# A change to a kernel

A Trainium2 kernel in Tile. Each change is traced through the code before it is run; then its result is given, and at the end why.

## The inputs

From the reference program:

~~~python
D_MODEL = 2048
BATCH = 1
SEQ = 512
DEPTH = 1
DEC_BATCH = 1
DEC_SEQ = 64
PAST_LEN = 512
CHUNK = 64
N_HEADS = 8
HEAD_DIM = 128
ATTN_W = N_HEADS * HEAD_DIM
CONV_GROUPS = 8
CONV_CH = D_MODEL - ATTN_W
CONV_WIDTH = 3
IN_COLS = 3 * ATTN_W + 3 * CONV_CH
D_FF = ((8 * D_MODEL + 3 * 256 - 1) // (3 * 256)) * 256
QBLOCK = 128
EPS = 1e-6
kernel_name = "stick_breaking_shortconv_hybrid_stream_step"
_drawn_inputs = setup_inputs
def setup_inputs(seed: int = 0) -> dict:
    key = jax.random.key(seed)
    ks = jax.random.split(key, 20)
    f32 = jnp.float32
    nrm = lambda k, shape, s: jax.random.normal(k, shape, f32) * s
    return {
        "x_prompt": nrm(ks[0], (BATCH, SEQ, D_MODEL), 1.0),
        "x_sample": nrm(ks[1], (DEC_BATCH, DEC_SEQ, D_MODEL), 1.0),
        "cache_k": nrm(ks[2], (DEPTH, DEC_BATCH, PAST_LEN, N_HEADS, HEAD_DIM), 1.0),
        "cache_v": nrm(ks[3], (DEPTH, DEC_BATCH, PAST_LEN, N_HEADS, HEAD_DIM), 1.0),
        "state_conv": nrm(ks[4], (DEPTH, DEC_BATCH, CONV_WIDTH - 1, CONV_CH), 1.0),
        "g_norm1": 1.0 + nrm(ks[5], (DEPTH, D_MODEL), 0.01),
        "w_in": nrm(ks[6], (DEPTH, D_MODEL, IN_COLS), D_MODEL ** -0.5),
        "g_q": 1.0 + nrm(ks[7], (DEPTH, HEAD_DIM), 0.01),
        "g_k": 1.0 + nrm(ks[8], (DEPTH, HEAD_DIM), 0.01),
        "conv_w": nrm(ks[9], (DEPTH, CONV_WIDTH, CONV_CH), CONV_WIDTH ** -0.5),
        "g_attn_out": 1.0 + nrm(ks[10], (DEPTH, ATTN_W), 0.01),
        "g_conv_out": 1.0 + nrm(ks[11], (DEPTH, CONV_CH), 0.01),
        "w_out": nrm(ks[12], (DEPTH, D_MODEL, D_MODEL), D_MODEL ** -0.5),
        "g_norm2": 1.0 + nrm(ks[13], (DEPTH, D_MODEL), 0.01),
        "w_gate": nrm(ks[14], (DEPTH, D_MODEL, D_FF), D_MODEL ** -0.5),
        "w_up": nrm(ks[15], (DEPTH, D_MODEL, D_FF), D_MODEL ** -0.5),
        "w_down": nrm(ks[16], (DEPTH, D_FF, D_MODEL), D_FF ** -0.5),
    }
def setup_inputs(seed=0):
    import zlib
    import numpy as np
    out = dict(_drawn_inputs(seed))
    spreads = {}
    factors = {'g_norm1': 3.739,
     'g_q': 8.0,
     'g_k': 5.404,
     'g_attn_out': 47.129,
     'g_conv_out': 43.536,
     'g_norm2': 31.593,
     'state_conv': 3.977}
    for name, (base, spread) in spreads.items():
        noise = np.random.default_rng([zlib.crc32(name.encode()), seed]).standard_normal(out[name].shape)
        drawn = base * np.exp(spread * noise) if base else spread * noise
        out[name] = __import__('jax').numpy.asarray(drawn.astype(out[name].dtype))
    for name, factor in factors.items():
        out[name] = (out[name] * factor).astype(out[name].dtype)
    return out
~~~

## The kernel

This version passes the check below. Parts that the changes do not touch are left out, as marked.

~~~python
import heapq
import math
from contextlib import ExitStack
import concourse.bass as bass
import concourse.tile as tile
from concourse import mybir
from concourse.masks import make_identity
from concourse._compat import with_exitstack
F32 = mybir.dt.float32
F32R = mybir.dt.float32r
AF = mybir.ActivationFunctionType
ALU = mybir.AluOpType
PSUM = bass.MemoryType.PSUM
P = 128
TP = 512
TS = 64
T = TP + TS
HALF = T // 2
HALVES = ((0, HALF), (HALF, T))
D = 2048
KD = D // P
NH = 8
AW = NH * P
NG = 8
CW = NG * P
FF = 5632
NFF = FF // P
# ... lines 28 to 31 left out
NP = KD // 2
NFP = NFF // 2
DC = D // 256
SLOTS = 7
FORMS = 7
# ... lines 37 to 53 left out
class Pipeline:
    def __init__(self):
        self.now, self.seq, self.heap = 0, 0, []
    def spawn(self, gen, delay=0):
        self.seq += 1
        heapq.heappush(self.heap, (self.now + delay, self.seq, gen))
# ... lines 60 to 66 left out
    def tick(self):
        self.now += 1
        self.run_due()
    def flush(self):
        while self.heap:
            self.now = max(self.now, self.heap[0][0])
            self.run_due()
# ... lines 74 to 80 left out
):
    nc = tc.nc
    mm = nc.tensor.matmul
    xp, xs = x_prompt[0], x_sample[0]
    ck, cv = cache_k[0, 0], cache_v[0, 0]
    w_in, w_out, w_gate, w_up, w_down = w_in[0], w_out[0], w_gate[0], w_up[0], w_down[0]
# ... lines 87 to 90 left out
    const = ctx.enter_context(tc.tile_pool(name="const", bufs=1, side="left"))
    wpool = ctx.enter_context(tc.tile_pool(name="wpool", bufs=2, side="left"))
    rpool = ctx.enter_context(tc.tile_pool(name="rpool", bufs=1, side="left"))
    tmp = ctx.enter_context(tc.tile_pool(name="tmp", bufs=2, side="left"))
    lpad = ctx.enter_context(tc.tile_pool(name="lpad", bufs=1, side="left"))
    lpad.tile([P, 8], F32, name="lpad_t")
    rpad = ctx.enter_context(tc.tile_pool(name="rpad", bufs=1, side="right"))
    rpad.tile([P, 56], F32, name="rpad_t")
    acon = tc.alloc_tile_pool(name="acon", bufs=1, side="left")
    xt_dram = tc.dram_tile([KD, P, T], F32, name="xt_dram")
    x2_dram = tc.dram_tile([KD, P, T], F32, name="x2_dram")
# ... lines 102 to 107 stand in the diff
    def col_chunk(w, col):
        specs.append((w[:, col : col + P].rearrange("(k p) c -> p k c", p=P), KD, P))
    for h in range(NH):
        for j in range(3):
            col_chunk(w_in, j * AW + h * P)
    for g in range(STD):
        for j in (1, 2, 0):
            col_chunk(w_in, 3 * AW + j * CW + g * P)
# ... lines 116 to 125 stand in the diff
    first_block = len(specs)
    ready = []
    raw_tile = {"A": wpool.tile([P, 2, 2048], F32, tag="raw", name="raw_a", bufs=1)}
    def weight_raw(i):
        src, nk, ncol = specs[i]
        raw = raw_tile["A"][:, i % 2, : nk * ncol]
        return raw, raw.rearrange("p (k c) -> p k c", k=nk), src
    def weight_split(i):
        nk, ncol = specs[i][1:]
        hi = wpool.tile([P, 2048], F32R, tag="whi", name=f"whi{i}")[:, : nk * ncol]
        lo = wpool.tile([P, 2048], F32R, tag="wlo", name=f"wlo{i}")[:, : nk * ncol]
        ready.append((hi.rearrange("p (k c) -> p k c", k=nk), lo.rearrange("p (k c) -> p k c", k=nk)))
        return hi, lo
# ... lines 139 to 146 left out
    def split_weight(lo_eng):
        raw = raws[len(ready)]
        n = specs[len(ready)][1] * specs[len(ready)][2]
        hi, lo = weight_split(len(ready))
# ... lines 151 to 153 left out
    def next_weight():
        i = pos[0]
        pos[0] += 1
        end = first_out if i < first_out else first_block
        while len(raws) < min(i + 2, end):
            load_weight()
        while len(ready) < min(i + 2, end):
            split_weight(nc.gpsimd if i == 2 else nc.vector)
        while len(raws) < min(i + 3, end):
            load_weight()
        out = ready[i]
        ready[i] = None
        return out
    pipe = Pipeline()
    def step(ps, whi, wlo, csl, two, k, nk, i):
        xh, xl = two(k, i)
        for n, (w_, x_) in enumerate(((whi, xh), (wlo, xh), (whi, xl))):
            mm(ps, w_[:, k, csl], x_, start=(k == 0 and n == 0), stop=(k == nk - 1 and n == 2))
    def product(ps, whi, wlo, csl, two, nk, i):
        for k in range(nk):
            step(ps, whi, wlo, csl, two, k, nk, i)
            pipe.tick()
    def split(hi, lo, src, lo_eng=None):
        nc.scalar.copy(out=hi, in_=src)
        (lo_eng or nc.vector).tensor_tensor(out=lo, in0=src, in1=hi.bitcast(F32), op=ALU.subtract)
    def parts(name):
        t = tmp.tile([P, 2, HALF], F32R, tag="hl", name=name)
        return t[:, 0], t[:, 1]
# ... lines 182 to 208 left out
    ps_z = tc.alloc_tile_pool(name="ps_z", bufs=1, space=PSUM)
    def misc(name):
        return ps_z.tile([P, 512], F32, tag="misc", name=name, bufs=2)
# ... lines 212 to 225 left out
        ps = misc("ps_vec")
# ... lines 227 to 232 left out
    def col(name, i=0):
        return vec[:, rows[name] + i : rows[name] + i + 1]
# ... lines 235 to 239 left out
    apool = tc.alloc_tile_pool(name="apool", bufs=1, side="left")
# ... lines 241 to 246 left out
    R1 = rpool.tile([P, T], F32, tag="R", name="R1", bufs=2)
    XCH = ((0, 1), (1, 2), (2, 4), (4, 6), (6, 8), (8, 12), (12, 16))
    SCH = ((0, 4), (4, 8), (8, 16))
# ... lines 250 to 254 left out
    def load_x(c):
        k0, k1 = XCH[c]
        xin[c] = hpool.tile([P, 4, (k1 - k0) * P], F32, name=f"xin{c}")
        nc.sync.dma_start(out=xin[c], in_=xp[:, k0 * P : k1 * P].rearrange("(i p) c -> p i c", p=P))
    def load_s(c):
        k0, k1 = SCH[c]
        xsn[c] = hpool.tile([TS, (k1 - k0) * P], F32, name=f"xsn{c}")
        nc.sync.dma_start(out=xsn[c], in_=xs[:, k0 * P : k1 * P])
    def turn_samples(c):
        k0, k1 = SCH[c]
        pss = misc(f"psx_s{c}")
# ... lines 266 to 268 left out
    def turn_x(kt, c, k, sc, pss):
# ... lines 270 to 275 left out
            st = hpool.tile([P, T], F32, tag="st", name=f"st{kt}", bufs=7)
        else:
            st = rpool.tile([P, T], F32, tag="R", name=f"st{kt}", bufs=2)
# ... lines 279 to 282 left out
        st = st.rearrange("p (i t) -> p i t", i=2)
        hi, lo = (xt[kt // 2][:, kt % 2, :, f, :] for f in range(2))
# ... lines 285 to 291 left out
    def square(c, i):
        src = xin[c][:, i, :] if i < 4 else xsn[c]
        r = src.shape[0]
        acc = ssx[:r, i, c : c + 1]
# ... lines 296 to 302 left out
    with tc.manual_schedule(engines={mybir.EngineType.Activation, mybir.EngineType.DVE, mybir.EngineType.SP}):
        raw, raw3, src = weight_raw(0)
        raws[0] = raw
        hi, lo = weight_split(0)
# ... lines 307 to 326 left out
        q0ps = [ps_pj.tile([P, HALF], F32, tag="pj", name="pj") for _ in HALVES]
        for kt in range(KD + LAG):
# ... lines 329 to 335 left out
            for sc, (k0, k1) in enumerate(SCH):
                if kt == k0:
                    pss, psc = turn_samples(sc), sc
# ... lines 339 to 378 left out
    def rsqrt_mean(dst, src, n, width, ms=None, t=None):
        if ms is None:
            ms = tmp.tile([P, HALF], F32, tag="ms", name="ms", bufs=1)[:, :width]
            t = tmp.tile([P, HALF], F32, tag="t", name="t", bufs=1)[:, :width]
        y = tmp.tile([P, HALF], F32, tag="y", name="y")[:, :width]
        nc.vector.tensor_scalar(out=ms, in0=src, scalar1=1.0 / n, scalar2=EPS, op0=ALU.mult, op1=ALU.add)
        nc.scalar.activation(out=y, in_=ms, func=AF.Ln)
        nc.scalar.activation(out=y, in_=y, func=AF.Exp, scale=-0.5)
        nc.vector.tensor_tensor(out=t, in0=y, in1=y, op=ALU.mult)
        nc.vector.scalar_tensor_tensor(out=t, in0=t, scalar=-0.5, in1=ms, op0=ALU.mult, op1=ALU.mult)
        nc.vector.scalar_tensor_tensor(out=dst, in0=t, scalar=1.5, in1=y, op0=ALU.add, op1=ALU.mult)
    def channel_sums(src_hi, src_lo, a, b, name):
        ps = misc(name)[:, : b - a]
        mm(ps, oner, src_hi, start=True, stop=False)
        mm(ps, oner, src_lo, start=False, stop=True)
        return ps
    UW = T + 4
    cpool = tc.alloc_tile_pool(name="cpool", bufs=1, reuse_waits="tile", side="left")
# ... lines 397 to 400 left out
    t1 = tc.alloc_tile_pool(name="t1", bufs=1, reuse_waits="tile", side="left")
# ... lines 402 to 407 left out
    def project(evac, banks=(None, None), defer=None, then=None):
        whi, wlo = next_weight()
# ... lines 410 to 415 left out
                ps = ps_pj.tile([P, HALF], F32, tag="pj", name="pj")
# ... lines 417 to 434 left out
            t = tmp.tile([P, 2, HALF], F32R, tag="hl", name="mx")
# ... lines 436 to 441 left out
        turn = [0]
        two = [parts("sqg") for _ in HALVES]
        for (sh, sl), (a, b) in zip(two, HALVES):
            split(sh, sl, acc_a[:, a:b])
        yield 6
        for (sh, sl), (a, b) in zip(two, HALVES):
# ... lines 448 to 471 left out
                bt["raw"] = apool.tile([P, 2048], F32, tag="oa", name="raw_c")
# ... lines 473 to 484 left out
    acc_a = rpool.tile([P, T], F32, tag="R", name="acc_a", bufs=2)
    def x_sums():
        raw = o_half[1][:, 2:4, :]
        four = raw.rearrange("p k (i t) -> p (k i) t", i=2)
        b11, b12, b21, b22 = (four[:, q, :] for q in range(4))
        stt, tt = nc.vector.scalar_tensor_tensor, nc.vector.tensor_tensor
# ... lines 491 to 516 left out
    def norm_evac(name, gcol, dst_f, dst_hi, dst_lo, first, after=None):
# ... lines 518 to 554 left out
    def attend(h, st):
# ... lines 556 to 609 left out
        mm(zb[3], trif, pb[3], stop=False, **kw)
        mm(zb[2][:, P:], neg1f, pb[3], stop=False, **kw)
        mm(zb[2], trir, ph[2], stop=False, **kw)
        mm(zb[2], trir, pl[2], stop=True, **kw)
        weights(2)
        yield 5
        mm(zb[1], trir, ph[1], stop=False, **kw)
        mm(zb[1], trir, pl[1], stop=False, **kw)
# ... lines 618 to 628 left out
        po = misc("po")
# ... lines 630 to 638 left out
        sh = t1.tile([P, T], F32R, tag="ph0", name="sph")
        sl = t1.tile([P, T], F32R, tag="pl0", name="spl")
# ... lines 641 to 676 left out
        st.update(vtok=vtok, vh=vh, vl=vl)
# ... lines 678 to 684 left out
    def head(h):
        st = {}
# ... lines 687 to 697 left out
        if h == 0:
            waiting = [(q_evac, ps, a, b) for ps, (a, b) in zip(q0ps, HALVES)]
# ... lines 700 to 719 left out
    bt = {}
    def open_b():
        pipe.flush()
        t1.release()
        bt["pool"] = bpool = tc.alloc_tile_pool(name="bpool", bufs=1, reuse_waits="tile", side="left")
        bt["stage"] = bpool.tile([P, NP, 2, HALF], F32R, tag="t3", name="hf")
        for q in (1, 2):
            load_sum(q)
        bt["acc"] = acon.tile([P, T], F32, tag="ac", name="acc_c")
# ... lines 729 to 744 left out
            nc.gpsimd.tensor_copy(u[:, TP + 2 + r : TP + 3 + r], col("st", r * NG + g))
# ... lines 746 to 802 left out
    def call_columns(gone):
        cfree.extend(gone)
        while cwanted:
# ... lines 806 to 812 left out
            raw = bt["raw"] if q == 2 else raw_tile["A"][:, q, :]
# ... lines 814 to 826 left out
    def conv_prepare(n, p_):
        st, tt, m = cst.setdefault(n, {"left": 7, "gone": []}), nc.vector.tensor_tensor, NP if n < NCU else NH // 2
# ... lines 829 to 833 left out
        at = st["at"]
# ... lines 835 to 848 left out
        src = at[p_]
        cturn[0] += 1
        whl = wpool.tile([P, 2, NP, P], F32R, tag=("whi", "wlo")[cturn[0] % 2], name="whl")[:, :, :m]
# ... lines 852 to 857 left out
        if early and p_ in (6, 7) and not first_sum:
# ... lines 859 to 870 left out
        if p_ in (5, 6, 7, 4):
# ... lines 872 to 875 left out
    def conv_multiply(ps, n, p_, start):
        whl, m = coper.pop((n, p_)), NP if n < NCU else NH // 2
        for j in range(m):
            xh, xl = conv_frames(n, p_, j)
# ... lines 880 to 883 left out
    def conv_run(n, p_):
        st, (kind, g) = cst[n], CU[n]
        def kept(tag):
            t = tmp.tile([P, HALF], F32, tag=tag, name="part", bufs=None if tag == "r" else 1)
            nc.scalar.copy(out=t, in_=st["y"])
            return t
        def done(c, i, ps, part=None):
# ... lines 891 to 915 left out
            x = (misc("psx3") if n == NCU else ps_z.tile([P, 512], F32, tag="z0", name="psx2"))[:, :HALF]
# ... lines 917 to 929 left out
            u4 = tmp.tile([P, HALF], F32, tag="ms", name="part", bufs=1)
# ... lines 931 to 938 left out
        else:
            conv_multiply(st["w"], n, 4, False)
            done(1, 0, st["w"], st["u2"])
            if kind == "u":
                end_u(g)
        st["left"] -= 1
        if not st["left"]:
            del cst[n]
    def load_forms(tile_, at, f):
        ft[f] = tile_[:, at : at + NH // 2]
        nc.sync.dma_start(out=ft[f].bitcast(F32), in_=form_dram[f - 1].rearrange("j f p t -> p j f t"))
    def open_out():
        xpool.release()
# ... lines 952 to 958 stand in the diff
        pipe.spawn(group_scale(bt["acc"], bt["R"], 7), 7 * 28)
# ... lines 960 to 966 stand in the diff
        yield 6
        pst = misc("ps_state")
        nc.tensor.transpose(pst[:32, :P], cstate.rearrange("p a r g -> p (a r g)"), ident)
        cst = rpool.tile([32, P], F32, name="cst")
# ... lines 971 to 973 left out
    x2t = []
    def x2(kt):
        return x2t[kt // 2][:, kt % 2, :]
# ... lines 977 to 1000 left out
    for k_, (n, p_) in enumerate(corder):
# ... lines 1002 to 1008 left out
        if n == NCU - 1 and p_ in (6, 7, 4):
            q = {6: 1, 7: 2, 4: 3}[p_]
            t = bt["pool"].tile([P, NH, 2, HALF], F32R, tag=f"t{q}", name=f"forms{q}")
            for at, f in enumerate({1: (1, 2), 2: (6, 7), 3: (5, 3)}[q]):
                load_forms(t, 4 * at, f)
# ... lines 1014 to 1019 left out
        if k_ in (len(corder) - 10, len(corder) - 5):
            load_weight()
        if k_ == len(corder) - 4:
# ... lines 1023 to 1040 stand in the diff
    cpool.release()
    apool.release()
    acon.release()
    h2pool = tc.alloc_tile_pool(name="h2pool", bufs=1, reuse_waits="tile", side="left")
    SB = 2 * FORMS
    h2s = [h2pool.tile([P, n * SB, HALF], F32R, tag=f"s{n}", name=f"h2_s{n}") for n in (2, 1)]
    h2z = h2pool.tile([P, 3 * KD - 3 * SB, HALF], F32R, tag="z", name="h2_z")
# ... lines 1048 to 1136 stand in the diff
        q = nc.gpsimd if fp == NFP - 1 else nc.sync
        q.dma_start(out=hid_dram[fp][2 * n - 2 : 2 * n].rearrange("f p t -> p f t"), in_=t.bitcast(F32))
    def put_forms(fp, c, i):
        h = hid[fp]
        def both(a, b, out, op=ALU.subtract):
            nc.vector.tensor_tensor(out=out, in0=a, in1=b, op=op)
        def last_forms():
            yield 10
            h["t1"] = h[0, 0]
            both(h[0, 1], h[0, 0], h["t1"])
            yield 4
            put_form(fp, 5, h["t1"])
# ... lines 1149 to 1183 left out
    def finish(kind, fp, c, i, ps, part=None):
        a, b = HALVES[i]
        if kind == "gate":
            s = gates[c, i] = tmp.tile([P, HALF], F32, tag="r" if i else "y", name="gs")
        else:
            s = tmp.tile([P, HALF], F32, tag="sq", name="ut") if c == i else h2pool.tile([P, HALF], F32, tag="hx", name="ux", bufs=2)
        if part is None:
            nc.vector.tensor_tensor(out=s, in0=ps, in1=R2[:, a:b], op=ALU.mult)
        else:
            nc.vector.tensor_tensor(out=s, in0=ps, in1=part, op=ALU.add)
            nc.vector.tensor_tensor(out=s, in0=s, in1=R2[:, a:b], op=ALU.mult)
        if kind == "gate":
            nc.scalar.activation(out=s, in_=s, func=AF.Silu)
            return
# ... lines 1198 to 1220 stand in the diff
    wanted += [(n, None) for n in range(NGU, len(UNITS))]
    def room(n, c):
        if c is not None:
            return [h for h in free if h == ("AB"[c], n % 2)]
        if UNITS[n][3] <= 4:
# ... lines 1226 to 1229 left out
    hold = []
    def load_columns(gone=(), one=False):
        free.extend(gone)
        while wanted and room(*wanted[0]) and (one or not hold):
            n, c = wanted.pop(0)
            one = False
            kind, i, a, m = UNITS[n]
            w = {"gate": w_gate, "up": w_up, "down": w_down}[kind]
            halves = room(n, c)
            for h in halves:
                free.remove(h)
            t = raw_tile[halves[0][0]]
            t = t[:, halves[0][1], :] if len(halves) == 1 else t.rearrange("p h e -> p (h e)")
            wide_ = P if c is not None else 2 * P
            c0 = 2 * i * P + (c or 0) * P
            t = t[:, : 2 * m * wide_]
            nc.sync.dma_start(out=t.rearrange("p (k e) -> p k e", e=wide_),
                              in_=w[2 * a * P : 2 * (a + m) * P, c0 : c0 + wide_].rearrange("(k p) c -> p k c", p=P))
            if c is None:
                v = t.rearrange("p (j s h c) -> p j s h c", s=2, h=2, c=P)
# ... lines 1250 to 1265 stand in the diff
            return [(slots[a + j][p_ - 1][:, 0, :], slots[a + j][p_ - 1][:, 1, :]) for j in range(m)]
# ... lines 1267 to 1276 stand in the diff
            continue
        if n == NGU - 1:
            order += [(n, 3), (n, 4), (n + 1, 1), (n + 1, 2), (n + 1, 6), (n + 1, 7), (n + 1, 5)]
            continue
        if n + 1 < NU:
            order.append((n + 1, 1))
        order += [(n, 3), (n, 4)] if n + 1 < NU else [(n, 4), (n, 3)]
        if n + 1 < NU:
            order += [(n + 1, p_) for p_ in (2, 6, 7, 5)]
    unit = {}
    operand = {}
    slot_turn = [0]
# ... lines 1289 to 1295 stand in the diff
        yield
        tt(out=st["a11"], in0=st["s1"], in1=st["a11"], op=ALU.subtract)
        yield 6
        tt(out=st["a12"], in0=st["a12"], in1=st["a11"], op=ALU.subtract)
        yield 3
    summing = []
    def prepare(n, p_):
        st = unit.setdefault(n, {"summed": -1})
# ... lines 1304 to 1309 stand in the diff
        if p_ == 3:
            while st["summed"] != 3:
                one_sum(n)
        src = {1: "a11", 2: "a12", 3: "a12", 4: "a22", 5: "s1", 6: "a11", 7: "a21"}[p_]
        slot_turn[0] += 1
        whl = wpool.tile([P, 2, NP, P], F32R, tag=("whi", "wlo")[slot_turn[0] % 2], name="whl")[:, :, :m]
        split(whl[:, 0], whl[:, 1], st[src])
        operand[n, p_] = whl
        if n >= NGU:
            if p_ == 1:
                summing.append(n)
            if summing and p_ != 2:
                k = summing[0]
                if unit[k]["summed"] != 6 or p_ == 6:
                    one_sum(k)
                if unit[k]["summed"] == 3:
                    summing.pop(0)
        if p_ in (3, 4):
            st["gone"] = st.get("gone", 0) + 1
            if n < NGU:
                load_columns(region.pop((n, p_ - 3))[1])
            elif st["gone"] == 2:
                load_columns(region.pop((n, 0))[1])
    def one_sum(n):
        st = unit[n]
        if "sums" not in st:
            st["sums"] = weight_sums(n)
        st["summed"] = next(st["sums"]) or 0
    def multiply(ps, n, p_, start):
        whl, xs_ = operand.pop((n, p_)), frames(n, p_)
        for j, (xh, xl) in enumerate(xs_):
# ... lines 1341 to 1344 left out
    def run(n, p_):
        st = unit[n]
        kind, fp = UNITS[n][:2]
        def kept(tag):
            t = tmp.tile([P, HALF], F32, tag=tag, name="part", bufs=1)
            nc.scalar.copy(out=t, in_=st["y"])
            return t
        def done(c, i, ps, part=None):
# ... lines 1353 to 1356 left out
        def add(c, i, ps, part=None):
            if kind != "down":
                return
            if n in first:
                if part is not None:
                    nc.vector.tensor_tensor(out=acc[fp, c, i], in0=ps, in1=part, op=ALU.add)
                else:
                    nc.scalar.copy(out=acc[fp, c, i], in_=ps)
                return
            if ps is not None:
                nc.vector.tensor_tensor(out=acc[fp, c, i], in0=ps, in1=acc[fp, c, i], op=ALU.add)
            if part is not None:
                nc.gpsimd.tensor_tensor(out=acc[fp, c, i], in0=acc[fp, c, i], in1=part, op=ALU.add)
        if kind == "down" and p_ == 1 and n in first:
            take_blocks(fp)
        later = n not in first
        if p_ == 1:
            st["y"] = ps_pj.tile([P, HALF], F32, tag="pj", name="psy")
# ... lines 1375 to 1382 stand in the diff
            multiply(st["y"], n, 6, False)
            st["u2"] = kept("ms" if n == NGU - 1 else "t")
            if later:
                add(1, 0, None, st["u2"])
        elif p_ == 7:
            st["w"] = ps_z.tile([P, 512], F32, tag=f"z{n % 2 + 1}", name="psw")[:, :HALF]
            multiply(st["w"], n, 7, True)
            if later:
                add(1, 1, st["w"])
        elif p_ == 5 and n == 0:
            x = misc("psx5")[:, :HALF]
# ... lines 1394 to 1396 left out
            u4 = tmp.tile([P, HALF], F32, tag="ms", name="part", bufs=1)
# ... lines 1398 to 1404 left out
        elif p_ == 3:
            multiply(st["y"], n, 3, False)
            add(0, 1, st["y"])
            done(0, 1, st["y"], st.get("p5"))
        else:
            multiply(st["w"], n, 4, False)
            add(1, 0, st["w"], None if later else st["u2"])
            done(1, 0, st["w"], st["u2"])
    visits = {d: [n for n in range(NGU, NU) if UNITS[n][1] == d] for d in range(DC)}
    first, last = {v[0] for v in visits.values()}, {v[-1] for v in visits.values()}
    residual = {}
    for d, v in visits.items():
        n = next(a for a, b in zip(v, v[1:]) if a >= NGU + 10 and b >= a + 4)
        residual.setdefault(n + 1, []).append(d)
# ... lines 1419 to 1424 stand in the diff
        if d in (0, 3):
# ... lines 1426 to 1433 stand in the diff
                    for _ in range(2)]
            for q, ap in enumerate(four):
                acc[d, q // 2, q % 2] = ap
            return
        else:
            pool, tag = (tmp, "hl") if d == 6 else (rpool, "R")
            two = [pool.tile([P, 2, HALF], F32, tag=tag, name=f"acc{d}", bufs=2) for _ in range(2)]
        for c, t in enumerate(two):
            both[d, c] = t
# ... lines 1443 to 1454 stand in the diff
        for c in range(2):
            for i, (a, b) in enumerate(HALVES):
                nc.gpsimd.dma_start(out=acc[d, c, i], in_=x2_dram[2 * d + c][:, a:b], accum_op=ALU.add)
    def load_pair(p):
        q = p % SLOTS
        if q in (3, 6):
            slots[p] = [t34[f][:, q // 6] for f in range(FORMS)]
            for f in range(FORMS):
# ... lines 1463 to 1472 stand in the diff
        d = UNITS[n][1]
        src, cs, f0 = acc[d, c, i], slice((2 * d + c) * P, (2 * d + c + 1) * P), HALVES[i][0]
        r = HALF - 2 * P
# ... lines 1476 to 1483 left out
        k0 = 0 if lone or i == 0 else r
# ... lines 1485 to 1487 left out
        elif (d, c) in one:
            rest = both[d, c].rearrange("p i t -> p (i t)")[:, 2 * P : 2 * P + 2 * r], 2 * P
        one[d, c] = i
        def work():
            yield 4 if quick else 9
            po = misc("pot")[:, : 3 * P]
            for q in range(2):
                nc.tensor.transpose(po[:, q * P : (q + 1) * P], src[:, k0 + q * P : k0 + (q + 1) * P], ident)
            if rest:
                nr = rest[0].shape[1]
                nc.tensor.transpose(po[:nr, 2 * P :], rest[0], ident)
            yield 0 if quick else 3
# ... lines 1500 to 1506 stand in the diff
                nc.sync.dma_start(out=yp[: 2 * P, cs].rearrange("(i p) c -> p i c", p=P), in_=ob)
            else:
                put(f0 + k0, ob[:, 0, :])
                put(f0 + k0 + P, ob[:, 1, :])
            if rest:
                put(rest[1], obs[:nr], nc.scalar if quick else nc.sync)
        pipe.spawn(work())
    turned = {(NGU - 1, 2): (0, 1), (NGU - 1, 6): (2, "w"), (NGU - 1, 7): (3, "w"), (NGU - 1, 5): (4,), (NGU - 1, 3): (5,)}
    PACE = 24
    pairs = []
# ... lines 1517 to 1530 stand in the diff
        for p in turned.get((n, p_), ()):
            if p == "w":
                load_columns(one=True)
            else:
                load_pair(p)
        if (n, p_) == (NGU - 1, 4):
            pairs.append(6)
            since = -16
            hold.clear()
            load_columns()
        if n >= NGU:
            pairs += calls[n - NGU] if p_ == 4 else ()
            since += UNITS[n][3]
            if pairs and since >= PACE:
                load_pair(pairs.pop(0))
                since = 0
        if p_ == 2:
            for d in residual.get(n, ()):
                add_residual(d)
# ... lines 1550 to 1559 stand in the diff
        "g_attn_out", "g_conv_out", "w_out", "g_norm2", "w_gate", "w_up", "w_down"]
_OUTS = [((1, 512, 2048), "float32"), ((1, 64, 2048), "float32"),
         ((1, 1, 512, 8, 128), "float32"), ((1, 1, 512, 8, 128), "float32"), ((1, 1, 2, 1024), "float32"),
         ((1, 1, 64, 8, 128), "float32"), ((1, 1, 64, 8, 128), "float32"), ((1, 1, 2, 1024), "float32")]
def kernel(**inputs):
# ... lines 1565 to 1571 left out
    for name in _INS:
        a = _np.ascontiguousarray(inputs[name])
        arrays[f"in_{name}_dram"] = a
        args.append(nc.dram_tensor(f"in_{name}_dram", a.shape, _mybir.dt.from_np(a.dtype), kind="ExternalInput").ap())
    for i, (shape, dtype) in enumerate(_OUTS):
        dt = _mybir.dt.from_np(_np.dtype(dtype))
        args.append(nc.dram_tensor(f"out_{i}_dram", shape, dt, kind="ExternalOutput").ap())
# ... lines 1579 to 1582 left out
~~~

## The check

Each version is built for the chip and then run in the instruction-level simulator with its race detector on. The run must end, and the outputs must be finite and agree with the reference within bounds. A version can fail by a data race, a semaphore race, a deadlock, NaN or inf, wrong values, a read of memory that it has not written, or a refusal by the build. The simulator fills memory that was never written with NaN and refuses most reads of bytes that still belong to an earlier tile. Tile gives a tile its slot at its first write; tiles of one tag take their slots in the order in which the code first writes them, while other ready work may be reordered; a deadlock over slots is found when the kernel is built. The race detector takes semaphore waits and drains, with what follows from them, as order. Queue order serves between TensorE's matmuls and transposes, except in the row-tile case below; on another engine it does not order a compute instruction's write after an earlier compute instruction's read, whatever the distance. It also counts as data races, when nothing orders them, two engines on one PSUM bank and 32-partition quadrant, reads included; two matmuls from different row tiles of one tiling mode into one bank and quadrant; and two Pool instructions in which different Q7 cores both read or both write the same 16 partitions, the cores being counted from each operand's start partition. A wait on an engine's compute instruction covers its earlier compute instructions. Most reads of SBUF or PSUM bytes last written under another tensor's name are refused, padding included.

## Change 1, to the kernel above

~~~diff
--- before.py
+++ after.py
@@ -102,6 +102,7 @@
     hid_dram = tc.dram_tile([NFP, 2 * FORMS, P, HALF], F32, name="hid_dram")
     xs_dram = tc.dram_tile([4, NP, 2, P, HALF], F32, name="xs_dram")
     mix_dram = tc.dram_tile([2, NG, 2, P, HALF], F32, name="mix_dram")
+    b22_dram = tc.dram_tile([NP, 2, P, HALF], F32, name="b22_dram")
     form_dram = tc.dram_tile([FORMS, NH // 2, 2, P, HALF], F32, name="form_dram")
     ps_pj = ctx.enter_context(tc.tile_pool(name="ps_pj", bufs=3, space=PSUM))
     specs = []
@@ -116,10 +117,7 @@
     first_out = len(specs)
     for c in range(D // 256):
         specs.append((w_out[AW:, c * 256 : (c + 1) * 256].rearrange("(k p) c -> p k c", p=P), NH, 256))
-    for w in (w_gate, w_up):
-        for kk in range(2):
-            specs.append((w[kk * 1024 : (kk + 1) * 1024, 0:256].rearrange("(k p) c -> p k c", p=P), 8, 256))
-    UNITS = [(kind, fp, 0, NP) for fp in range(1, NFP) for kind in ("gate", "up")]
+    UNITS = [(kind, fp, 0, NP) for fp in range(NFP) for kind in ("gate", "up")]
     NGU = len(UNITS)
     calls = down_calls()
     UNITS += [("down", d, a, b - a) for d, a, b in DOWN]
@@ -952,7 +950,7 @@
         bt["y"] = ypool = tc.alloc_tile_pool(name="ypool", bufs=1, reuse_waits="tile", side="right")
         x2t.extend(ypool.tile([P, 2, T], F32, tag=f"y{j}", name=f"x2_{j}") for j in range(NP))
         bt["m"] = tc.alloc_tile_pool(name="mpool", bufs=1, reuse_waits="tile", side="right")
-        bt["mc"] = bt["m"].tile([P, 2, NG, 2, HALF], F32R, name="mixc")
+        bt["mc"] = [bt["m"].tile([P, NG, 2, HALF], F32R, tag=f"m{i}", name=f"mixc{i}") for i in range(2)]
         bt["R"] = rpool.tile([P, T], F32, tag="R", name="R_c", bufs=2)
         pipe.spawn(load_rest())
         pipe.spawn(state_out())
@@ -960,7 +958,7 @@
     def load_rest():
         for i in range(2):
             yield 80
-            nc.sync.dma_start(out=bt["mc"][:, i].bitcast(F32), in_=mix_dram[i].rearrange("k f p t -> p k f t"))
+            nc.sync.dma_start(out=bt["mc"][i].bitcast(F32), in_=mix_dram[i].rearrange("k f p t -> p k f t"))
     def add_x(d):
         nc.gpsimd.dma_start(out=x2t[d], in_=xt_dram[2 * d : 2 * d + 2].rearrange("k p t -> p k t"), accum_op=ALU.add)
     def state_out():
@@ -1023,18 +1021,21 @@
             split_weight(nc.vector)
     turn_mode.close()
     ypool, mpool, mc, R_c = (bt[n] for n in ("y", "m", "mc", "R"))
-    def out_proj(two, R, after=None):
+    def out_proj(two, R, after, ahead):
         for c in range(D // 256):
             whi, wlo = next_weight()
-            for j in range(2):
-                kt = 2 * c + j
-                for i, (a, b) in enumerate(HALVES):
-                    ps = ps_pj.tile([P, HALF], F32, tag="pj", name="pjo")
-                    product(ps, whi, wlo, slice(j * P, (j + 1) * P), two, 8, i)
-                    t = tmp.tile([P, HALF], F32, tag="r", name="po")
-                    nc.vector.tensor_tensor(out=t, in0=ps, in1=R[:, a:b], op=ALU.mult)
-                    nc.vector.tensor_tensor(out=x2(kt)[:, a:b], in0=t, in1=x2(kt)[:, a:b], op=ALU.add)
-                if after:
+            turns_ = [(j, i) for j in range(2) for i in range(2)]
+            if c == D // 256 - 1:
+                turns_ = [(j, i) for i in range(2) for j in range(2)]
+                ahead()
+            for n, (j, i) in enumerate(turns_):
+                kt, (a, b) = 2 * c + j, HALVES[i]
+                ps = ps_pj.tile([P, HALF], F32, tag="pj", name="pjo")
+                product(ps, whi, wlo, slice(j * P, (j + 1) * P), two, 8, i)
+                t = tmp.tile([P, HALF], F32, tag="r", name="po")
+                nc.vector.tensor_tensor(out=t, in0=ps, in1=R[:, a:b], op=ALU.mult)
+                nc.vector.tensor_tensor(out=x2(kt)[:, a:b], in0=t, in1=x2(kt)[:, a:b], op=ALU.add)
+                if i == 1:
                     after(kt)
     pipe.flush()
     bt["pool"].release()
@@ -1048,89 +1049,62 @@
     places = [h2s[0][:, q, :] for q in range(2 * SB)] + [h2z[:, q, :] for q in range(6)]
     places += [h2s[1][:, q, :] for q in range(SB)]
     h2a = [(places[2 * k], places[2 * k + 1]) for k in range(KD)]
-    b22s = [(places[2 * k], places[2 * k + 1]) for k in range(KD, KD + NP)]
-    b12pool = tc.alloc_tile_pool(name="b12pool", bufs=1, reuse_waits="tile", side="left")
-    b12h = b12pool.tile([P, NP, HALF], F32R, name="b12h")
-    b12l = b12pool.tile([P, NP, HALF], F32R, name="b12l")
-    acc2t = b12pool.tile([P, 2, HALF], F32, tag="acc2", name="acc2")
-    acc2 = [acc2t[:, i, :] for i in range(2)]
-    def h2(kt, i):
-        if i == 0:
-            return h2a[kt]
-        return b22s[kt // 2] if kt % 2 else (b12h[:, kt // 2, :], b12l[:, kt // 2, :])
+    t1s = [(places[2 * k], places[2 * k + 1]) for k in range(KD, KD + NP)]
+    t2pool = tc.alloc_tile_pool(name="t2pool", bufs=1, reuse_waits="tile", side="left")
+    t2t = t2pool.tile([P, 2 * NP, HALF], F32R, name="t2t")
+    spool = tc.alloc_tile_pool(name="spool", bufs=1, reuse_waits="tile", side="left")
+    acc2t = spool.tile([P, NP, P], F32, tag="s1", name="acc2").rearrange("p j c -> p (j c)")
+    acc2 = [acc2t[:, i * HALF : (i + 1) * HALF] for i in range(2)]
+    t34 = []
     def after_b2(kt):
+        j = kt // 2
         for i, (a, b) in enumerate(HALVES):
-            hi, lo = h2(kt, i)
             src = x2(kt)[:, a:b]
-            nc.scalar.activation(out=hi, in_=src, func=AF.Copy, scale=col("g2", kt))
-            nc.vector.scalar_tensor_tensor(out=lo, in0=src, scalar=col("g2", kt), in1=hi.bitcast(F32),
-                                           op0=ALU.mult, op1=ALU.subtract)
+            if i == 0 or kt % 2:
+                hi, lo = parts("b22") if i else h2a[kt]
+                nc.scalar.activation(out=hi, in_=src, func=AF.Copy, scale=col("g2", kt))
+                nc.vector.scalar_tensor_tensor(out=lo, in0=src, scalar=col("g2", kt), in1=hi.bitcast(F32),
+                                               op0=ALU.mult, op1=ALU.subtract)
+                if i:
+                    for f, t in enumerate((hi, lo)):
+                        nc.sync.dma_start(out=b22_dram[j, f], in_=t.bitcast(F32))
             if kt == 0:
                 nc.scalar.activation(out=acc2[i], in_=src, func=AF.Square)
             else:
                 sq = tmp.tile([P, HALF], F32, tag="sq", name="sq2")
                 nc.scalar.activation(out=sq, in_=src, func=AF.Square)
                 nc.gpsimd.tensor_tensor(out=acc2[i], in0=acc2[i], in1=sq, op=ALU.add)
-        if kt % 4 == 3:
-            m = kt // 4
-            for k in (4 * m, 4 * m + 2):
-                nc.sync.dma_start(out=x2_dram[k : k + 2].rearrange("k p t -> p k t"), in_=x2t[k // 2])
-    out_proj(lambda k, i: (mc[:, i, k, 0, :], mc[:, i, k, 1, :]), R_c, after_b2)
-    R2 = rpool.tile([P, T], F32, tag="R", name="R2", bufs=2)
-    parts2 = []
-    for i in range(2):
-        sh, sl = parts("sq2")
-        split(sh, sl, acc2[i])
-        parts2.append((sh, sl))
-    def row_scale2():
-        for i, (a, b) in enumerate(HALVES):
-            ss = channel_sums(*parts2[i], a, b, "ss2")
-            rsqrt_mean(R2[:, a:b], ss, D, HALF)
-    mpool.release()
-    tpool = tc.alloc_tile_pool(name="tpool", bufs=1, reuse_waits="tile", side="right")
-    t12 = tpool.tile([P, 2, NP - 1, 2, HALF], F32R, name="t12")
-    t12z = tpool.tile([P, 2, 2, HALF], F32R, tag="t12z", name="t12z")
-    t34 = []
-    def frame_sum(p_, j, f):
-        q = {5: 0, 6: 1, 7: 0, 4: 1}[p_]
-        return t34[j][:, q, f, :] if p_ in (7, 4) else t12[:, q, j, f, :] if j < NP - 1 else t12z[:, q, f, :]
-    turn = [0]
-    def ps_tile(name):
-        turn[0] += 1
-        if turn[0] % 2:
-            return ps_pj.tile([P, HALF], F32, tag="pj", name=name)
-        return ps_z.tile([P, 512], F32, tag=f"z{turn[0] // 2 % 3}", name=name)[:, :HALF]
-    def frame_sums():
-        for j in range(NP):
-            ev, od = x2(2 * j), x2(2 * j + 1)
-            ge, go = col("g2", 2 * j), col("g2", 2 * j + 1)
-            b11 = tmp.tile([P, HALF], F32, tag="ms", name="b11", bufs=1)
-            b22 = tmp.tile([P, HALF], F32, tag="t", name="b22", bufs=1)
-            nc.scalar.activation(out=b11, in_=ev[:, :HALF], func=AF.Copy, scale=ge)
-            nc.scalar.activation(out=b22, in_=od[:, HALF:], func=AF.Copy, scale=go)
-            ta = b12pool.tile([P, 2, HALF], F32, tag="ta", name="ta")
-            tb = b12pool.tile([P, 2, HALF], F32, tag="tb", name="tb")
-            t1, t2, t3, t4 = ta[:, 0], ta[:, 1], tb[:, 0], tb[:, 1]
-            nc.vector.scalar_tensor_tensor(out=t1, in0=ev[:, HALF:], scalar=ge, in1=b11, op0=ALU.mult, op1=ALU.subtract)
-            nc.vector.tensor_tensor(out=t2, in0=b22, in1=t1, op=ALU.subtract)
-            nc.vector.scalar_tensor_tensor(out=t3, in0=ev[:, HALF:], scalar=ge, in1=b22, op0=ALU.mult, op1=ALU.subtract)
-            nc.vector.scalar_tensor_tensor(out=t4, in0=od[:, :HALF], scalar=go, in1=t2, op0=ALU.mult, op1=ALU.subtract)
-            two = t12[:, :, j] if j < NP - 1 else t12z
-            split(two[:, :, 0, :], two[:, :, 1, :], ta)
-            t34.append(ypool.tile([P, 2, 2, HALF], F32R, tag=f"y{j}", name=f"t34_{j}"))
-            split(t34[j][:, :, 0, :], t34[j][:, :, 1, :], tb)
-            yield 9
+        if kt % 2:
+            nc.sync.dma_start(out=x2_dram[kt - 1 : kt + 1].rearrange("k p t -> p k t"), in_=x2t[j])
+            pipe.spawn(frame_sums(j), 2)
+    def frame_sums(j):
+        ev, od = x2(2 * j), x2(2 * j + 1)
+        ge, go = col("g2", 2 * j), col("g2", 2 * j + 1)
+        b11 = tmp.tile([P, HALF], F32, tag="ms", name="b11", bufs=1)
+        b22 = tmp.tile([P, HALF], F32, tag="t", name="b22", bufs=1)
+        nc.scalar.activation(out=b11, in_=ev[:, :HALF], func=AF.Copy, scale=ge)
+        nc.scalar.activation(out=b22, in_=od[:, HALF:], func=AF.Copy, scale=go)
+        ta = spool.tile([P, 2, HALF], F32, tag="ta", name="ta")
+        t3, t4 = (h2pool.tile([P, HALF], F32, tag="hx", name=f"sum{q}", bufs=2) for q in (3, 4))
+        t1, t2 = ta[:, 0], ta[:, 1]
+        stt = nc.vector.scalar_tensor_tensor
+        stt(out=t3, in0=ev[:, HALF:], scalar=ge, in1=b22, op0=ALU.mult, op1=ALU.subtract)
+        stt(out=t1, in0=ev[:, HALF:], scalar=ge, in1=b11, op0=ALU.mult, op1=ALU.subtract)
+        nc.vector.tensor_tensor(out=t2, in0=b22, in1=t1, op=ALU.subtract)
+        stt(out=t4, in0=od[:, :HALF], scalar=go, in1=t2, op0=ALU.mult, op1=ALU.subtract)
+        yield 6
+        t34.append(ypool.tile([P, 2, 2, HALF], F32R, tag=f"y{j}", name=f"t34_{j}"))
+        split(t34[j][:, 0, 0, :], t34[j][:, 0, 1, :], t3)
+        split(t2t[:, 2 * j, :], t2t[:, 2 * j + 1, :], t2)
+        yield 6
+        split(*t1s[j], t1)
+        split(t34[j][:, 1, 0, :], t34[j][:, 1, 1, :], t4)
     gates = {}
     hid = {}
     spare = []
-    stage0 = [lambda: tmp.tile([P, 2, HALF], F32R, tag="hl", name="form"),
-              lambda: rpool.tile([P, 2, HALF], F32R, tag="R", name="form_R", bufs=2),
-              lambda: tmp.tile([P, 2, HALF], F32R, tag="hl", name="form")]
     def put_form(fp, n, src):
         if fp == NFP - 1 and n > 3:
             t = spare.pop(0)()
-        elif fp == 0 and stage0:
-            t = stage0.pop(0)()
         else:
             t = tmp.tile([P, 2, HALF], F32R, tag="hl", name="form")
         split(t[:, 0], t[:, 1], src)
@@ -1198,23 +1172,6 @@
         nc.vector.tensor_tensor(out=s, in0=s, in1=gates.pop((c, i)), op=ALU.mult)
         hid.setdefault(fp, {})[c, i] = s
         put_forms(fp, c, i)
-    def wide(kind, hold=None):
-        pss = {}
-        for kk in range(2):
-            whi, wlo = next_weight()
-            for i, j in ((1, 0), (1, 1), (0, 0), (0, 1)):
-                if kk == 0:
-                    pss[j, i] = ps_tile("pw")
-                for k in range(8):
-                    xh, xl = h2(8 * kk + k, i)
-                    for n, (w_, x_) in enumerate(((whi, xh), (wlo, xh), (whi, xl))):
-                        mm(pss[j, i], w_[:, k, j * P : (j + 1) * P], x_,
-                           start=(kk == 0 and k == 0 and n == 0), stop=(kk == 1 and k == 7 and n == 2))
-                    pipe.tick()
-                if kk == 1:
-                    finish(kind, 0, j, i, pss[j, i])
-            if hold and kk == 0:
-                hold()
     region = {}
     free = []
     wanted = [(0, 0), (1, 0), (0, 1), (1, 1)] + [(n, c) for n in range(2, NGU) for c in range(2)]
@@ -1250,16 +1207,8 @@
                 region[n, 0], region[n, 1] = (v[:, :, :, 0, :], halves), (v[:, :, :, 1, :], ())
             else:
                 region[n, c] = t.rearrange("p (j s c) -> p j s c", s=2, c=P), halves
-    pipe.spawn(frame_sums(), 20)
-    wide("gate", row_scale2)
-    load_columns([("A", 0)])
-    wide("up", lambda: load_columns([("A", 1)]))
-    pipe.flush()
-    b12pool.release()
-    w2pool = tc.alloc_tile_pool(name="w2pool", bufs=1, reuse_waits="tile", side="left")
-    raw_tile["B"] = w2pool.tile([P, 2, 2048], F32, name="raw_b")
-    load_columns([("B", 0), ("B", 1)])
     slots = {}
+    late = {}
     def frames(n, p_):
         kind, _, a, m = UNITS[n]
         if kind == "down":
@@ -1267,10 +1216,14 @@
         if p_ < 3:
             return h2a[p_ - 1 :: 2]
         if p_ == 3:
-            return b22s
-        return [(frame_sum(p_, j, 0), frame_sum(p_, j, 1)) for j in range(m)]
+            return [(late["b22"][:, 2 * j, :], late["b22"][:, 2 * j + 1, :]) for j in range(m)]
+        if p_ == 5:
+            return t1s
+        if p_ == 6:
+            return [(t2t[:, 2 * j, :], t2t[:, 2 * j + 1, :]) for j in range(m)]
+        return [(t34[j][:, int(p_ == 4), 0, :], t34[j][:, int(p_ == 4), 1, :]) for j in range(m)]
     NU = len(UNITS)
-    order = [(0, 1), (0, 2), (1, 1), (1, 2), (0, 6), (0, 7), (0, 5), (0, 3), (0, 4), (1, 6), (1, 7), (1, 5)]
+    order = [(0, 1), (0, 2), (1, 1), (1, 2), (0, 7), (0, 6), (0, 5), (0, 3), (0, 4), (1, 6), (1, 7), (1, 5)]
     for n in range(1, NU):
         if n == NGU - 2:
             order += [(n + 1, 1), (n + 1, 2), (n, 3), (n + 1, 6), (n + 1, 7), (n + 1, 5), (n, 4)]
@@ -1289,7 +1242,7 @@
     def weight_sums(n):
         st, m, tt = unit[n], UNITS[n][3], nc.vector.tensor_tensor
         st["a21"], st["a22"] = (region[n, 1][0][:, :, q, :] for q in range(2))
-        st["s1"] = w2pool.tile([P, NP, P], F32, tag="s1", name="s1")[:, :m]
+        st["s1"] = spool.tile([P, NP, P], F32, tag="s1", name="s1")[:, :m]
         tt(out=st["s1"], in0=st["a21"], in1=st["a22"], op=ALU.add)
         yield
         tt(out=st["a21"], in0=st["a21"], in1=st["a11"], op=ALU.subtract)
@@ -1304,6 +1257,9 @@
         m = UNITS[n][3]
         if p_ == 1:
             st["a11"], st["a12"] = (region[n, 0][0][:, :, q, :] for q in range(2))
+        if p_ == 7 and n == 0:
+            one_sum(n)
+            one_sum(n)
         if p_ == 6:
             while st["summed"] != 6:
                 one_sum(n)
@@ -1375,8 +1331,10 @@
             multiply(st["y"], n, 1, True)
             st["p1"] = kept("ms")
         elif p_ == 2:
-            x = ps_z.tile([P, 512], F32, tag="z0", name="psx2")[:, :HALF]
+            x = misc("psx3")[:, :HALF] if n == 1 else ps_z.tile([P, 512], F32, tag="z0", name="psx2")[:, :HALF]
             multiply(x, n, 2, True)
+            if n == 0:
+                row_scale2()
             add(0, 0, x, st["p1"])
             done(0, 0, x, st["p1"])
         elif p_ == 6:
@@ -1419,6 +1377,7 @@
     acc = {}
     both, one = {}, {}
     down = {}
+    turn = [0]
     def take_blocks(d):
         if d in (0, 1, 3):
             spare_block({0: "z", 1: "t", 3: "ax"}[d])
@@ -1426,8 +1385,8 @@
             z = down["z"]
             two = [z[:, 0:2, :], z[:, 2:4, :]] if d == 0 else [z[:, 4:6, :], down["ax"]]
         elif d < 3:
-            t = down["t"] if d == 1 else ypool.tile([P, 4, HALF], F32, tag=f"y{NP - 1}", name=f"acc{d}")
-            two = [t[:, 0:2, :], t[:, 2:4, :]]
+            t = None if d == 1 else ypool.tile([P, 4, HALF], F32, tag=f"y{NP - 1}", name=f"acc{d}")
+            two = down["t"] if d == 1 else [t[:, 0:2, :], t[:, 2:4, :]]
         elif d < 6:
             four = [pool.tile([P, HALF], F32, tag=tag, name=f"acc{d}", bufs=2)
                     for pool, tag in (((tmp, "y"), (tmp, "r")) if d == 4 else ((tmp, "sq"), (h2pool, "hx")))
@@ -1443,12 +1402,17 @@
             for i in range(2):
                 acc[d, c, i] = t[:, i, :]
     def spare_block(name):
-        if name not in down:
-            pool, n, tag = {"z": (h2pool, 6, "z"), "t": (tpool, 4, "t12z"), "ax": (down["pool"], 2, "ax")}[name]
+        if name in down:
+            return
+        if name == "t":
+            down["t"] = [t[:, SB : SB + 2, :].bitcast(F32) for t in (t2t, late["b22"])]
+        else:
+            pool, n, tag = {"z": (h2pool, 6, "z"), "ax": (spool, 2, "ta")}[name]
             down[name] = pool.tile([P, n, HALF], F32, tag=tag, name=f"acc_{name}")
     def spare_tile(name, q):
         spare_block(name)
-        return down[name][:, 2 * q : 2 * q + 2, :].bitcast(F32R)
+        t = down["t"][q] if name == "t" else down[name][:, 2 * q : 2 * q + 2, :]
+        return t.bitcast(F32R)
     for name, q in (("t", 0), ("t", 1), ("ax", 0), ("z", 2)):
         spare.append(lambda name=name, q=q: spare_tile(name, q))
     def add_residual(d):
@@ -1463,10 +1427,9 @@
                 nc.sync.dma_start(out=slots[p][f].bitcast(F32),
                                   in_=hid_dram[p][2 * f : 2 * f + 2].rearrange("f p t -> p f t"))
             return
-        if q in (2, 4):
-            t = t12[:, 1 - q // 4].rearrange("p j f t -> p (j f) t")
-        else:
-            t = h2s[q // 5][:, SB * (q % 5) : SB * (q % 5 + 1), :]
+        t = {2: t2t, 4: h2s[1], 5: late["b22"]}.get(q, h2s[0])
+        at = SB if q == 1 else 0
+        t = t[:, at : at + SB, :]
         slots[p] = [t[:, 2 * f : 2 * f + 2, :] for f in range(FORMS)]
         nc.sync.dma_start(out=t.bitcast(F32), in_=hid_dram[p].rearrange("f p t -> p f t"))
     def store_y(n, c, i):
@@ -1500,7 +1463,8 @@
             ob = src[:, k0 : k0 + 2 * P].rearrange("p (i c) -> p i c", c=P)
             nc.scalar.copy(out=ob, in_=po[:, : 2 * P].rearrange("p (i c) -> p i c", c=P))
             if rest:
-                obs = down["pool"].tile([2 * r, P], F32, tag="obs", name="obs", bufs=4)
+                turn[0] += 1
+                obs = late["raw"][: 2 * r, 4096 + turn[0] % 4 * P : 4096 + (turn[0] % 4 + 1) * P]
                 nc.scalar.copy(out=obs[:nr], in_=po[:nr, 2 * P :])
             yield 0 if quick else 4
             if i == 0:
@@ -1517,14 +1481,33 @@
     since = 0
     mode = ExitStack()
     AHEAD = 4
-    for k_ in range(AHEAD):
+    def ahead():
+        load_columns([("A", 0), ("A", 1)])
+        for k_ in range(2):
+            prepare(*order[k_])
+    out_proj(lambda k, i: (mc[i][:, k, 0, :], mc[i][:, k, 1, :]), R_c, after_b2, ahead)
+    late["raw"] = mpool.tile([P, 2 * NP * HALF], F32, tag="m0", name="raw_b")
+    raw_tile["B"] = late["raw"][:, :4096].rearrange("p (h e) -> p h e", h=2)
+    load_columns([("B", 0), ("B", 1)])
+    late["b22"] = mpool.tile([P, 2 * NP, HALF], F32R, tag="m1", name="b22t")
+    nc.sync.dma_start(out=late["b22"].bitcast(F32), in_=b22_dram.rearrange("j f p t -> p (j f) t"))
+    R2 = rpool.tile([P, T], F32, tag="R", name="R2", bufs=2)
+    parts2 = []
+    for i in range(2):
+        sh, sl = parts("sq2")
+        split(sh, sl, acc2[i])
+        parts2.append((sh, sl))
+    def row_scale2():
+        for i, (a, b) in enumerate(HALVES):
+            ss = channel_sums(*parts2[i], a, b, "ss2")
+            rsqrt_mean(R2[:, a:b], ss, D, HALF)
+    for k_ in range(2, AHEAD):
         prepare(*order[k_])
     for k_, (n, p_) in enumerate(order):
         if (n, p_) == (NGU - 1, 1):
             hold.append(True)
             mode.enter_context(tc.manual_schedule(engines={mybir.EngineType.Activation, mybir.EngineType.DVE,
                                                            mybir.EngineType.SP, mybir.EngineType.Pool}))
-            down["pool"] = tc.alloc_tile_pool(name="dpool", bufs=1, reuse_waits="tile", side="left")
         run(n, p_)
         if k_ + AHEAD < len(order):
             prepare(*order[k_ + AHEAD])
@@ -1550,10 +1533,10 @@
     assert not pairs
     pipe.flush()
     mode.close()
-    down["pool"].release()
-    tpool.release()
+    mpool.release()
     ypool.release()
-    w2pool.release()
+    spool.release()
+    t2pool.release()
     ps_z.release()
     h2pool.release()
 _INS = ["x_prompt", "x_sample", "cache_k", "cache_v", "state_conv", "g_norm1", "w_in", "g_q", "g_k", "conv_w",
~~~

### Trace

1. The hunks, in order.
 - `b22_dram`: a new DRAM tile [8, 2, 128, 288].
 - `specs` loses the four gate/up blocks, and `UNITS` now starts at `fp` 0.
 - `mixc` becomes two tiles, tags `m0` and `m1`, with `load_rest` to match.
 - `out_proj` gets `ahead` and another turn order for c = 7.
 - `b12pool` gives way to `t2pool` (`t2t`) and `spool` (`s1`, `ta`). `after_b2` spills b22 and spawns `frame_sums(j)`, which uses tags `ms`, `t`, `ta`, `hx`, `y{j}`.
 - `stage0`, `wide`, `tpool` and `w2pool` go.
 - `frames` reads `late["b22"]`, `t1s`, `t2t` and `t34`; `order` swaps (0, 7) and (0, 6).
 - `weight_sums` takes `s1` from `spool`; `prepare` does two `one_sum` calls at (0, 7).
 - `run` with p_ = 2 uses `misc` for n = 1 and calls `row_scale2()` for n = 0.
 - Spare blocks, `load_pair`, `store_y`, the driver and the releases are renamed to match.

2. `mixc` and `m0`/`m1`. `bt["mc"][i]` is loaded whole by DMA, and `mc[i][:, k, f, :]` is read for half i. `late["raw"]` [P, 4608] fp32 then takes `m0` and `late["b22"]` takes `m1`; both are 18432 bytes, like the tiles that they replace. In the last chunk half 0 goes first, so `m0` frees early. `raw_tile["B"]` is the first 4096 columns. `obs` takes 4096 + (turn % 4)·128, whose last end is 4608, exactly the edge. Each is written by a DMA or copy before its read. It closes.

3. b22 spill. For odd kt and i = 1, `parts("b22")` gives hi and lo, and `nc.sync.dma_start(out=b22_dram[j, f], ...)` stores both; j runs 0 to 7, so all 16 rows are written. The load `b22_dram.rearrange("j f p t -> p (j f) t")` puts hi of j at 2j and lo at 2j + 1, as `frames` for p_ = 3 reads them. Store and load are tracked through the DRAM tile. It closes.

4. `frame_sums(j)` lifetimes. One chunk makes 4 × 8 = 32 ticks, and a sum runs 2 + 6 + 6 = 14 ticks after its spawn, so sum j ends before sum j + 1 begins for j = 0 to 6. The pair `hx` (bufs 2) therefore turns over cleanly. `t34_j` takes `y{j}` from `x2_j`; its first write comes after the stage that reads `ev` and `od`, and the x2 store is issued before the spawn. Is any `x2_j` reader traced later? The residual comes from `x2_dram`, so none is printed. For j = 7 the spawn follows the last product, so its stages run on ticks after `out_proj`, where `run(0, 1)` begins. The tick inside `multiply` is in lines left out. b11 and b22 are read only in the stage that writes them, so `ms` and `t` are free again after it.

5. Weight sums of unit 0. `prepare(0, 7)` calls `one_sum` twice: the first writes s1 = a21 + a22, the second a21 − a11. `src` for 7 is a21, so the operand is right. `prepare(0, 6)` then continues until `yield 6`, after a11 = s1 − a11, and `prepare(0, 3)` until 3. Both earlier readers, the splits of a11 and a12, came in `ahead()`. The tag `s1` was held by `acc2` (576 of 1024 floats), whose last readers are the `sq2` splits, traced before order[4] is prepared. It closes.

6. Space. The old left side held `b12pool`: 18432 + 2304 + 4608 = 25344 bytes beside the 36864 of `mpool`. The new one holds 18432 + 4096 + 2304 = 24832 beside the same `mpool`. There is no growth. The releases mirror the stacks: `mpool`, `ypool` on the right; `spool`, `t2pool`, then `h2pool` on the left.

7. `row_scale2` inside `run(0, 2)`. `run(0, 1)` ends with `st["p1"] = kept("ms")`, a `tmp` tile of tag `ms` with `bufs=1`; call it A. In `run(0, 2)` the code is `multiply(x, n, 2, True)`, `row_scale2()`, `add(...)`, `done(0, 0, x, st["p1"])`. `add` returns at once for a gate. So A is read only through `done`, after `row_scale2()`. `row_scale2` calls `rsqrt_mean(R2[:, a:b], ss, D, HALF)` with no `ms`, so it makes `tmp.tile(..., tag="ms", ..., bufs=1)`; call it B. B's first write, `tensor_scalar(out=ms, ...)`, needs A's only slot.

8. Can A be released first by reordering? Its reader in `finish` is `nc.vector.tensor_tensor(out=s, in0=ps, in1=part, op=ALU.add)`, which does not read `R2`; only the next line does. The manual schedule of Activation, DVE, SP and Pool begins at (NGU − 1, 1), so here their ready work may move, and this add might overtake B's write. The suspicion stands or falls on the add's output tile.

9. The output is `s = gates[c, i] = tmp.tile([P, HALF], F32, tag="r" if i else "y", name="gs")`. With i = 0 the tag is `y`. `rsqrt_mean` also makes `y = tmp.tile(..., tag="y")`, once per half, so two `y` tiles stand before `gs` in code order. Tiles of one tag get their first writes in code order, and `tmp` has two buffers. `gs` must thus follow y of half 0 and y of half 1, and must also wait for one of their slots.

10. The chain then closes on itself. Half 0's y is first written by `activation(out=y, in_=ms, func=AF.Ln)`, which reads B. B waits for A's slot. A waits for the add that writes `gs`. `gs` waits for both y tiles. Half 1 adds another `ms` tile of the same kind. The body of `done` is left out; direct or deferred, its read of p1 follows `row_scale2()` and writes a `y` tile through `finish`. The removed `wide` called `row_scale2` as `hold`, before any p1 existed, so this meeting is new.

11. Remaining places. The `sq2` pair holds both `hl` buffers until `channel_sums` reads them in `row_scale2`; no other `hl` write is printed in between. For n = 1, `misc("psx3")` has two buffers and is allocated after the `ss2` tiles. `t2t[:, SB : SB + 2]` covers rows 14 and 15, beyond the 14 rows that `load_pair` fills. Nothing there fails over slots.

12. Weighing. Arithmetic, indices and DRAM spills agree. The slot cycle among `ms` and `y` does not depend on timing: it is fixed by code order with one `ms` buffer. The forecast is that the build finds a deadlock over slots around `row_scale2()` in unit 0.

Verdict before the run: it deadlocks (chance of passing: 10 in 100).

### Result

The version deadlocked.

~~~text
DeadlockException: Deadlock detected!
Tile ms_10696 (needed by I-10699, InstTensorScalarPtr from kernel.py::382) is waiting for a slot of tag 'ms' (without tag= or offset=, a tile's tag is its name) of pool 'tmp' (bufs=1); all of that tag's slots are held by part_10656.
Tile psx3_10755 (needed by I-10756, InstMatmult from kernel.py::1298) is waiting for a slot of tag 'misc' of pool 'ps_z' (bufs=2); all of that tag's slots are held by ss2_10693, ss2_10705.
Tile whl_10818 (needed by I-10819, InstTensorCopy from kernel.py::175) is waiting for a slot of tag 'wlo' of pool 'wpool' (bufs=2); all of that tag's slots are held by whl_10661, whl_10752.
Tile whl_10789 (needed by I-10790, InstTensorCopy from kernel.py::175) is waiting for a slot of tag 'whi' of pool 'wpool' (bufs=2); all of that tag's slots are held by whl_10612, whl_10722.
If the tiles on a line above must be live at the same time, raise bufs= for their tag or give some of them another tag.
  line 1562, in kernel: with _tile.TileContext(nc) as tc:
~~~

## Why change 1 failed

Another version passed the same check. Against the failing version (the hunks that bear on the fault; 9 others are left out):

~~~diff
--- before.py
+++ after.py
@@ -1329,7 +1333,7 @@
         if p_ == 1:
             st["y"] = ps_pj.tile([P, HALF], F32, tag="pj", name="psy")
             multiply(st["y"], n, 1, True)
-            st["p1"] = kept("ms")
+            st["p1"] = kept("ms" if n else "acc")
         elif p_ == 2:
             x = misc("psx3")[:, :HALF] if n == 1 else ps_z.tile([P, 512], F32, tag="z0", name="psx2")[:, :HALF]
             multiply(x, n, 2, True)
~~~

`run(0, 1)` ends with `st["p1"] = kept("ms")`, a `tmp` tile whose tag has `bufs=1`. In `run(0, 2)` the new `row_scale2()` stands before `done(0, 0, x, st["p1"])`, and `add` returns at once for a gate. `rsqrt_mean` asks for the same tag, `tag="ms"`, so `ms_10696`, first written by I-10699, needs the slot that `part_10656` holds, as the message says.

The part is freed only after the add in `finish` reads it, likely reached through the left-out body of `done`. That add writes `gs`, tag `y` for i = 0. Both `y` tiles of `rsqrt_mean` come earlier in the code, and first writes of one tag keep code order. Their first write, the Ln, reads `ms`. The cycle closes: ms, part, gs, y, ms.

The other lines are likely consequences: `ss2_10693` and `ss2_10705` wait for `rsqrt_mean` to read them, so `psx3_10755` has no bank, and the `whl` tiles queue behind.

`kept("ms" if n else "acc")` moves unit 0's part to another tag, so `rsqrt_mean` finds `ms` free. That cures the cycle. For other units `kept("ms")` stays, harmless here because `row_scale2()` runs for n = 0 alone. The deciding rule is the stated Tile one on tag order and slots; the message confirms the held `ms` slot, while the `y` order is read from the code.

On a chip. The build stops while the instructions are being ordered, so no program exists and nothing reaches a chip.

The trace in hindsight. The forecast was right. Step 7 found the shared single `ms` slot, and step 9 decided it: `gs` takes tag `y` behind both `y` tiles of `rsqrt_mean`. The message names the pair as `ms_10696` and `part_10656`. Step 10 rests on the left-out body of `done`, as it says. Recounted, step 6's 25344 and 24832 bytes hold, as do 18432 in step 2, and 32 and 14 ticks in step 4. Step 11's `psx3` appears in the message, but as a tile held up behind the two `ss2` tiles. The result settles the slot doubt; the later DMA reuse in steps 2, 3 and 11 was not run in this version.

To carry over. When a helper that allocates single-buffer scratch is moved between the write and the last read of a kept tile, check whether they share a tag, and whether the reader's own output waits behind the helper's tiles of another tag.
